# A change to a kernel

A Trainium2 kernel in Tile. Each change is traced through the code before it is run; then its result is given, and at the end why.

## The inputs

From the reference program:

~~~python
D_MODEL = 1024
BATCH = 1
SEQ = 256
DEPTH = 1
HEAD_DIM = 64
RWKV_HEADS = 8
RWKV_WIDTH = RWKV_HEADS * HEAD_DIM
MOBA_HEADS = 8
MOBA_WIDTH = MOBA_HEADS * HEAD_DIM
DECAY_LORA = 64
AAA_LORA = 64
GATE_LORA = 160
MOBA_BLOCK = 256
MOBA_TOPK = 3
Q_CHUNK = 64
ROT_DIM = HEAD_DIM // 4
ROPE_THETA = 500000.0
D_FF = 2816
CONV_WIDTH = 3
NORM_EPS = 1e-6
GN_EPS = 64e-5
N_BRANCH = 2
RWKV_IN = 3 * RWKV_WIDTH + DECAY_LORA + AAA_LORA + GATE_LORA
MOBA_IN = 3 * MOBA_WIDTH
GATE_IN = N_BRANCH * D_MODEL
IN_COLS = RWKV_IN + MOBA_IN + GATE_IN
kernel_name = 'hybrid_rwkv7_moba_convffn_block'
_drawn_inputs = setup_inputs
def setup_inputs(seed: int = 0) -> dict:
    key = jax.random.key(seed)
    ks = iter(jax.random.split(key, 32))
    L = DEPTH
    f32 = jnp.float32
    def nrm(shape, scale):
        return jax.random.normal(next(ks), shape, f32) * scale
    def unif(shape, lo, hi):
        return jax.random.uniform(next(ks), shape, f32, lo, hi)
    x = nrm((BATCH, SEQ, D_MODEL), 1.0)
    positions = jnp.broadcast_to(jnp.arange(SEQ, dtype=jnp.int32), (BATCH, SEQ))
    return {
        'x': x,
        'positions': positions,
        'norm1_g': 1.0 + nrm((L, D_MODEL), 0.02),
        'w_in': nrm((L, D_MODEL, IN_COLS), D_MODEL ** -0.5),
        'rwkv_mu': unif((L, RWKV_IN), 0.0, 1.0),
        'w_decay_up': nrm((L, DECAY_LORA, RWKV_WIDTH), 0.5 * DECAY_LORA ** -0.5),
        'decay_bias': unif((L, RWKV_WIDTH), -6.5, -1.5),
        'w_aaa_up': nrm((L, AAA_LORA, RWKV_WIDTH), 0.5 * AAA_LORA ** -0.5),
        'aaa_bias': nrm((L, RWKV_WIDTH), 0.1),
        'w_gate_up': nrm((L, GATE_LORA, RWKV_WIDTH), GATE_LORA ** -0.5),
        'rwkv_k_k': 0.85 + nrm((L, RWKV_WIDTH), 0.05),
        'rwkv_k_a': 1.0 + nrm((L, RWKV_WIDTH), 0.05),
        'rwkv_r_k': nrm((L, RWKV_HEADS, HEAD_DIM), 0.1),
        'rwkv_ln_g': 1.0 + nrm((L, RWKV_WIDTH), 0.02),
        'rwkv_ln_b': nrm((L, RWKV_WIDTH), 0.02),
        'q_norm_g': 1.0 + nrm((L, HEAD_DIM), 0.02),
        'k_norm_g': 1.0 + nrm((L, HEAD_DIM), 0.02),
        'w_branch_a': nrm((L, RWKV_WIDTH, D_MODEL), RWKV_WIDTH ** -0.5),
        'w_branch_b': nrm((L, MOBA_WIDTH, D_MODEL), MOBA_WIDTH ** -0.5),
        'w_out': nrm((L, D_MODEL, D_MODEL), D_MODEL ** -0.5),
        'norm2_g': 1.0 + nrm((L, D_MODEL), 0.02),
        'w_ffn_up': nrm((L, D_MODEL, 2 * D_FF), D_MODEL ** -0.5),
        'ffn_conv_w': nrm((L, CONV_WIDTH, D_FF), CONV_WIDTH ** -0.5),
        'ffn_conv_b': nrm((L, D_FF), 0.02),
        'w_ffn_down': nrm((L, D_FF, D_MODEL), D_FF ** -0.5),
    }
def setup_inputs(seed=0):
    import zlib
    import numpy as np
    out = dict(_drawn_inputs(seed))
    spreads = {}
    factors = {'norm1_g': 3.945,
     'w_decay_up': 8.0,
     'aaa_bias': 4.131,
     'rwkv_k_k': 30.566,
     'rwkv_k_a': 2.938,
     'rwkv_ln_g': 60.685,
     'rwkv_ln_b': 57.073,
     'q_norm_g': 29.251,
     'k_norm_g': 28.695,
     'norm2_g': 11.317,
     'ffn_conv_b': 16.134}
    for name, (base, spread) in spreads.items():
        noise = np.random.default_rng([zlib.crc32(name.encode()), seed]).standard_normal(out[name].shape)
        drawn = base * np.exp(spread * noise) if base else spread * noise
        out[name] = jnp.asarray(drawn.astype(out[name].dtype))
    for name, factor in factors.items():
        out[name] = (out[name] * factor).astype(out[name].dtype)
    return out
~~~

## The kernel

This version passes the check below. Parts that the changes do not touch are left out, as marked.

~~~python
import math
from contextlib import ExitStack
import numpy as np
import concourse.bass as bass
import concourse.tile as tile
from concourse import mybir
F32 = mybir.dt.float32
F32R = mybir.dt.float32r
I32 = mybir.dt.int32
AF = mybir.ActivationFunctionType
OP = mybir.AluOpType
AX = mybir.AxisListType
PSUM = bass.MemoryType.PSUM
DRAM = bass.MemoryType.DRAM
S = 256
D = 1024
H = 8
N = 64
CW = 512
DFF = 2816
RWKV_IN = 1824
MOBA0 = RWKV_IN
GATE0 = RWKV_IN + 3 * CW
ROT = 16
HALF = 8
NORM_EPS = 1e-6
GN_EPS = 64e-5
GATE_AT = 33
SLACK = {"chain": 1.7, "att": 1.4, "lv1": 2.5, "gn": 2.0}
DEC = math.exp(-0.5)
NEG = -3.0e38
def body(tc, x, positions, norm1_g, w_in, rwkv_mu, w_decay_up, decay_bias, w_aaa_up,
         aaa_bias, w_gate_up, k_k, k_a, r_k, ln_g, ln_b, q_norm_g, k_norm_g, w_branch_a,
         w_branch_b, w_out, norm2_g, w_up, conv_w, conv_b, w_down, out):
    nc = tc.nc
    act, dve, pool, pe = nc.scalar, nc.vector, nc.gpsimd, nc.tensor
    ctx = ExitStack()
    with ctx:
        cst = ctx.enter_context(tc.tile_pool(name="cst", bufs=1))
        wp = ctx.enter_context(tc.tile_pool(name="wp", bufs=1))
        sb = ctx.enter_context(tc.tile_pool(name="sb", bufs=1))
        ps = ctx.enter_context(tc.tile_pool(name="ps", bufs=1, space=PSUM))
        dr = ctx.enter_context(tc.tile_pool(name="dr", bufs=1, space=DRAM))
        joined = [False]
        NB4, NRAW, NHI, NLO = 10, 4, 4, 3
        def b8(name, shape):
            return sb.tile(shape, F32, name=name, tag="b8", bufs=5)
        def b4(name, shape=(128, 4, 256), dt=F32):
            return sb.tile(list(shape), dt, name=name, tag="b4", bufs=NB4)
        def by(name, shape=(128, 4, 256), dt=F32):
            return cst.tile(list(shape), dt, name=name, tag="by", bufs=4)
        def t1(name, shape=(128, 256), dt=F32):
            return sb.tile(list(shape), dt, name=name, tag="c1", bufs=8)
        def b2(name, shape, dt=F32):
            return sb.tile(shape, dt, name=name, tag="b2", bufs=9)
        def acc(name="acc"):
            return ps.tile([128, 512], F32, name=name, tag="acc", bufs=3)
        def chp(name="ch"):
            return ps.tile([128, 512], F32, name=name, tag="ch", bufs=3)
        def atp(name="at"):
            return ps.tile([128, 512], F32, name=name, tag="at", bufs=2)
        xr = x.rearrange("b s d -> (b s) d")
        def load_x():
            xs = []
            for t in range(2):
                xt = b4("x").rearrange("p a b -> p (a b)")
                for cs in (slice(0, 512), slice(512, 1024)):
                    nc.sync.dma_start(xt[:, cs], xr[t * 128:(t + 1) * 128, cs])
                xs.append(xt)
            return xs
        def rows(ap, n):
            return ap.rearrange("o d -> (o d)").rearrange("(n c) -> n c", c=128)
        p0 = t1("p0", (8, 128))
        p1 = t1("p1", (51, 128))
        mu1 = rwkv_mu[0]
        rk1 = r_k[0].rearrange("h n -> (h n)").rearrange("(n c) -> n c", c=128)
        x_sb = load_x()
        early = [b8("early", [128, 2, 1024]) for _ in range(2)]
        AR = b8("AR", [128, 16, 2, 64])
        ones = cst.tile([128, 512], mybir.dt.bfloat16, name="ones")
        idle = acc("idle")
        def keep_warm(n):
            for _ in range(n):
                pe.matmul(idle, ones[:, 0:128], ones, start=True, stop=True)
        jp = t1("jp", (128, 128), I32)
        jl = t1("jl", (128, 2, 64), I32)
        ident = cst.tile([128, 128], F32, name="ident")
        eps1 = cst.tile([128, 2], F32, name="eps1")
        warm = cst.tile([128, 1], F32, name="warm")
        gmask = cst.tile([128, 128], F32, name="gmask")
        bones = cst.tile([128, 128], F32, name="bones")
        bonr = cst.tile([128, 128], F32R, name="bonr")
        rowf = cst.tile([128, 1], F32, name="rowf")
        mhalf = cst.tile([128, 4], F32, name="mhalf")
        m16 = cst.tile([128, 64], F32, name="m16")
        m32 = cst.tile([128, 64], F32, name="m32")
        cmask = cst.tile([128, 128], F32, name="cmask")
        rst = cst.tile([128, 4 * S], mybir.dt.bfloat16, name="rst")
        def late_consts():
            pool.memset(rst, 1.0)
            pool.memset(rst.rearrange("p (c i) -> p c i", i=64)[:, :, 0:1], 0.0)
            pool.memset(mhalf, -0.5)
            pool.memset(bones, 0.0)
            for q in range(2):
# ... lines 105 to 115 left out
                    pool.memset(m32[32 * q:32 * q + 32, 0:32], 1.0)
        def masks():
            dve.tensor_reduce(rowf, ident.rearrange("p (a b c) -> p a b c", a=4, b=2)[:, :, 1, :],
                              axis=AX.XY, op=OP.add)
            dve.tensor_scalar(m16, m16, rowf, None, op0=OP.mult)
        par = cst.tile([128, 59], F32, name="par")
        cpar = cst.tile([128, 88], F32, name="cpar")
        G1, MU, DB, AB, KK_, KA, RK, LG, LB, G2 = 0, 8, 23, 27, 31, 35, 39, 43, 47, 51
        omm = cst.tile([128, 15], F32, name="omm")
        omka = cst.tile([128, 4], F32, name="omka")
        def late_params():
            pt = atp("pt")
            pe.transpose(pt[:, 0:51], p1, ident[:51, :51])
            dve.tensor_copy(par[:, 8:59], pt[:, 0:51])
            dve.tensor_scalar(omm, par[:, MU:MU + 15], -1.0, 1.0, op0=OP.mult, op1=OP.add)
            dve.tensor_scalar(omka, par[:, KA:KA + 4], -1.0, 1.0, op0=OP.mult, op1=OP.add)
        def col(i):
            return par[:, i:i + 1]
        wdu = cst.tile([128, CW], F32, name="wdu")
        cst.tile([128, 848], F32, name="gap")
        gqk = cst.tile([128, 2, 64], F32, name="gqk")
        posi = sb.tile([128, 2], I32, name="posi")
        loads, at_ = [], 0
        for r, n in ((mu1[0:1792].rearrange("(n c) -> n c", c=128), 14),
                     (bass.AP(tensor=mu1.tensor, offset=mu1.offset + 1792, ap=[[32, 1], [0, 4], [1, 32]]), 1),
                     (rows(decay_bias, 4), 4), (rows(aaa_bias, 4), 4), (rows(k_k, 4), 4), (rows(k_a, 4), 4),
                     (rk1, 4), (rows(ln_g, 4), 4), (rows(ln_b, 4), 4), (rows(norm2_g, 8), 8)):
            dst = p1[at_:at_ + n]
            loads.append((dst if at_ != 14 else dst.rearrange("n (r c) -> n r c", c=32), r))
            at_ += n
        loads += [(wdu[0:64], w_decay_up[0]), (wdu[64:128], w_aaa_up[0])]
        for i, g in enumerate((q_norm_g, k_norm_g)):
            loads.append((gqk[:, i], bass.AP(tensor=g.tensor, offset=g.offset, ap=[[0, 128], [1, 64]])))
        loads.append((posi, positions[0].rearrange("(t p) -> p t", p=128)))
        def small_loads(n):
            for _ in range(n):
                nc.gpsimd.dma_start(*loads.pop(0))
        last_exp = []
        trig = cst.tile([128, 2, 2, HALF], F32, name="trig")
        def rope_tables():
            ang = sb.tile([128, 2, 2, HALF], F32, name="ang")
            posf = sb.tile([128, 2], F32, name="posf")
            dve.tensor_copy(posf, posi)
            inv = sb.tile([128, HALF], F32, name="inv")
            fr = (500000.0 ** (-np.arange(HALF) / HALF)).astype(np.float32)
            for i in range(HALF):
                dve.memset(inv[:, i:i + 1], float(fr[i]))
            for t in range(2):
                dve.tensor_scalar(ang[:, 0, t], inv, posf[:, t:t + 1], None, op0=OP.mult)
            turns = sb.tile([128, 2, 2, HALF], F32, name="turns")
            MAGIC = 12582912.0
            dve.tensor_scalar(turns[:, 0], ang[:, 0], 1.0 / (2 * math.pi), None, op0=OP.mult)
            dve.tensor_scalar(turns[:, 1], turns[:, 0], 0.25, None, op0=OP.add)
            dve.tensor_scalar(turns, turns, MAGIC, None, op0=OP.add)
            dve.tensor_scalar(turns, turns, MAGIC, None, op0=OP.subtract)
            c1 = 6.28125
            c2 = float(np.float32(round((2 * math.pi - c1) * 2 ** 20) / 2 ** 20))
            c3 = 2 * math.pi - c1 - c2
            dve.tensor_copy(ang[:, 1], ang[:, 0])
            for c in (c1, c2, c3):
                dve.scalar_tensor_tensor(ang, turns, -c, ang, op0=OP.mult, op1=OP.add)
            dve.tensor_scalar(ang[:, 1], ang[:, 1], math.pi / 2, None, op0=OP.add)
            dve.tensor_scalar(ang, ang, 3.1415925, -3.1415925, op0=OP.min, op1=OP.max)
            with tc.issue_after(last_exp[0]):
                act.activation(trig, ang, AF.Sin)
        queue, raws, halves, ready = [], [], [], []
        nlo = [1]
        def load_next(first=False, into=None):
            if queue:
                ap = queue.pop(0)
                raw = wp.tile([128, 1024], F32, name="raw", tag="raw", bufs=NRAW) if into is None else into
                if ap is None:
                    nc.sync.dma_start(raw[:, 0:CW], w_gate_up[0, 0:128])
                    for r in range(4):
                        nc.sync.dma_start(raw[32 * r:32 * r + 32, CW:2 * CW], w_gate_up[0, 128:160])
                    raws.append((raw, 2, CW))
                    return
                k, c = ap.shape[1], ap.shape[2]
                rv = raw[:, :k * c].rearrange("p (k c) -> p k c", k=k)
                for ks in ((slice(0, 2), slice(2, 4)) if first else (slice(0, k),)):
                    nc.sync.dma_start(rv[:, ks], ap[:, ks])
                raws.append((raw, k, c))
        def spread(t, k, c):
            v = t[:, :k * c]
            if c >= 128:
                return v
            return v.rearrange("p (k c) -> p k c", k=k)[:, :, None, :].to_broadcast([128, k, 128 // c, c])
        def wide(t, k, c):
            v = t[:, :k * max(c, 128)]
            return v if c >= 128 else v.rearrange("p (k r c) -> p k r c", k=k, c=c)
        nhi = [0]
        def split_hi():
            if raws:
                nhi[0] += 1
                eng = dve if nhi[0] in (4, 5, 6) else act
                raw, k, c = raws.pop(0)
                hi = wp.tile([128, 1024], F32R, name="whi", tag="whi", bufs=NHI)
                if eng is act:
                    act.copy(wide(hi, k, c), spread(raw, k, c))
                else:
                    eng.tensor_copy(wide(hi, k, c), spread(raw, k, c))
                halves.append((raw, hi, k, c))
        def split_lo(eng=dve):
            if halves:
                raw, hi, k, c = halves.pop(0)
                n = k * max(c, 128)
                lo = wp.tile([128, 1024], F32R, name="wlo", tag="wlo", bufs=NLO)
                eng.tensor_tensor(wide(lo, k, c), spread(raw, k, c), wide(hi, k, c).bitcast(F32), op=OP.subtract)
                ready.append((hi[:, :n].rearrange("p (k c) -> p k c", k=k),
                              lo[:, :n].rearrange("p (k c) -> p k c", k=k)))
                nlo[0] += 1
                if not NRAW < nlo[0] <= NRAW + 4:
                    load_next()
        taken = [2]
        def weights(n=1):
            w = ready.pop(0)
            taken[0] += 1
            for _ in range(n):
                split_lo()
                split_hi()
            return w
        win = w_in[0].rearrange("(k p) c -> p k c", p=128)
        def run(gen):
            for _ in gen:
                pass
        def wst(o, n, xh, xl):
            nk, k0 = xh.shape[1], 0
            while k0 < nk:
                wh, wl = weights()
                kb = wh.shape[1]
                for m in range(n):
                    om, ms = o[:, m * 256:m * 256 + 256], slice(m * 128, m * 128 + 128)
                    for k in range(kb):
                        pe.matmul(om, wh[:, k, ms], xh[:, k0 + k], start=k0 + k + m == 0, stop=False,
                                  skip_group_check=True)
                        pe.matmul(om, wh[:, k, ms], xl[:, k0 + k], start=False, stop=False,
                                  skip_group_check=True)
                    for k in range(kb):
                        pe.matmul(om, wl[:, k, ms], xh[:, k0 + k], start=False,
                                  stop=k0 + k == nk - 1 and m == n - 1, skip_group_check=True)
                    yield 0.33 * kb, 0
                k0 += kb
        def xst(ps_, xh, xl, ahead=False):
            nk, k0 = xh.shape[1], 0
            kb = 1024 // ps_[0].shape[1]
            while k0 < nk:
                wh, wl = weights({nk - 2 * kb: 2, nk - kb: 0}.get(k0, 1) if ahead else 1)
                kb = wh.shape[1]
                for t in range(2):
                    ts = slice(t * 128, t * 128 + 128)
                    for k in range(kb):
                        K = k0 + k
                        pe.matmul(ps_[t], xh[:, K, ts], wh[:, k], start=K == 0, stop=False)
                        pe.matmul(ps_[t], xl[:, K, ts], wh[:, k], start=False, stop=False)
                    for k in range(kb):
                        K = k0 + k
                        pe.matmul(ps_[t], xh[:, K, ts], wl[:, k], start=False, stop=K == nk - 1)
                    yield 0.65 * kb, 0
                k0 += kb
        wb = [wa_[0].rearrange("(k p) c -> p k c", p=128) for wa_ in (w_branch_a, w_branch_b)]
        wo = w_out[0].rearrange("(k p) c -> p k c", p=128)
        wu = w_up[0].rearrange("(k p) c -> p k c", p=128)
        wd = w_down[0].rearrange("(k p) c -> p k c", p=128)
        def kh(ap, c0, n):
            kb = 1024 // n
            return [ap[:, k:k + kb, c0:c0 + n] for k in range(0, ap.shape[1], kb)]
        queue += kh(win, 1536, 256)
        for c, n in ((512, 256), (768, 256), (0, 256), (256, 256), (MOBA0, CW), (1024, 256), (1280, 256),
                     (MOBA0 + CW, CW), (GATE0 + D, 256), (MOBA0 + 2 * CW, CW), (GATE0 + D + 256, 256),
                     (GATE0 + D + 512, 256), (GATE0 + D + 768, 256)):
            queue += [win[:, k:k + 1, 1792:2336] for k in range(8)] if c == MOBA0 else kh(win, c, n)
        for j in range(4):
            queue += kh(win, GATE0 + 256 * j, 256)
        for br in (1, 0):
            for j in range(4):
                queue += kh(wb[br], 256 * j, 256)
        WCUT = (0, 512, 1024)
        for c0, c1 in zip(WCUT, WCUT[1:]):
            queue += kh(wo, c0, c1 - c0)
        for j in range(11):
            queue += kh(wu, 256 * j, 256) + kh(wu, DFF + 256 * j, 256)
            if j:
                queue += [wd[:, 2 * j - 2:2 * j - 1, :], wd[:, 2 * j - 1:2 * j, :]]
        queue += [wd[:, 20:21, :], wd[:, 21:22, :]]
        queue.insert(GATE_AT, None)
        hx = cst.tile([128, 4144], F32R, name="hx", tag="hx")[:, 48:4144]
        hx = hx.rearrange("p (k a s) -> p k a s", k=8, a=2)
        hh, hl = hx[:, :, 0], hx[:, :, 1]
        def first_steps():
            for i in range(NRAW):
                load_next(i == 0)
            for t in early:
                for i in range(2):
                    load_next(into=t[:, i])
            dve.memset(ones, 1.0)
            dve.memset(eps1[:, 0:1], NORM_EPS)
            dve.memset(eps1[:, 1:2], GN_EPS)
            keep_warm(8)
            nc.scalar.dma_start(p0, rows(norm1_g, 8))
            pool.iota(jp, pattern=[[1, 128]], base=0, channel_multiplier=-1)
            pool.tensor_scalar(ident, jp, 0.0, None, op0=OP.is_equal)
            for q in range(2):
                pool.iota(jl[64 * q:64 * q + 64], pattern=[[0, 2], [1, 64]], base=0, channel_multiplier=-1)
            small_loads(11)
            act.activation(warm, eps1[:, 0:1], AF.Sqrt)
            ss = sb.tile([128, 2, 2], F32, name="ss1")
            rs = sb.tile([128, 2], F32, name="rs1")
            pt = atp("pt")
            pts = [f("xt").rearrange("p (k t c) -> p k t c", k=2, t=2) for f in (acc, acc, chp, chp, chp, atp, atp)]
            def at(k):
                return pts[min(k, 6)][:, k // 7]
            for t in range(2):
                xn = [b2("xn1", [128, 512]) for _ in range(2)]
                for hf in range(2):
                    act.activation(xn[hf], x_sb[t][:, hf * 512:hf * 512 + 512], AF.Square,
                                   accum_out=ss[:, t, hf:hf + 1])
                    if hf == 0:
                        dve.tensor_scalar(ss[:, t, 0:1], ss[:, t, 0:1], 1.0 / D, NORM_EPS,
                                          op0=OP.mult, op1=OP.add)
                act.activation(rs[:, t:t + 1], ss[:, t, 1:2], AF.Sqrt, scale=1.0 / D, bias=ss[:, t, 0:1])
                dve.reciprocal(rs[:, t:t + 1], rs[:, t:t + 1])
                for hf in range(2):
                    src = x_sb[t][:, hf * 512:hf * 512 + 512]
                    if t and hf:
                        act.activation(xn[hf], src, AF.Copy, scale=rs[:, t:t + 1])
                    else:
                        dve.tensor_scalar(xn[hf], src, rs[:, t:t + 1], None, op0=OP.mult)
                if t == 0:
                    pe.transpose(pt[:, 0:8], p0, ident[:8, :8])
                    keep_warm(3)
                    dve.tensor_copy(par[:, 0:8], pt[:, 0:8])
                for k in range(8):
                    pe.transpose(at(k)[:, t], xn[k // 4][:, k % 4 * 128:k % 4 * 128 + 128], ident)
                if t == 0:
                    keep_warm(4)
            def high(k):
                act.activation(hh[:, k], at(k).rearrange("p t c -> p (t c)"), AF.Copy, scale=col(G1 + k))
            def low(k):
                dve.scalar_tensor_tensor(hl[:, k], at(k).rearrange("p t c -> p (t c)"), col(G1 + k),
                                         hh[:, k].bitcast(F32), op0=OP.mult, op1=OP.subtract)
            def tiles(nm):
                return wp.tile([128, 1024], F32R, name=nm, tag=nm, bufs=NHI if nm == "whi" else NLO)
            raw, _, _ = raws.pop(0)
            hi, lo = tiles("whi"), tiles("wlo")
            hs = [slice(i * 512, i * 512 + 512) for i in range(2)]
            dve.tensor_copy(hi[:, hs[0]], raw[:, hs[0]])
            pool.tensor_copy(hi[:, hs[1]], raw[:, hs[1]])
            for k in range(4):
                high(k)
            for i in range(2):
                pool.tensor_tensor(lo[:, hs[i]], raw[:, hs[i]], hi[:, hs[i]].bitcast(F32), op=OP.subtract)
            load_next()
            small_loads(len(loads))
            for k in range(4):
                low(k)
            raw1, k1, c1 = raws.pop(0)
            hi1 = tiles("whi")
            act.copy(hi1[:, hs[0]], raw1[:, hs[0]])
            dve.tensor_copy(hi1[:, hs[1]], raw1[:, hs[1]])
            halves.append((raw1, hi1, k1, c1))
            nhi[0] += 1
            for k in range(4, 8):
                high(k)
                low(k)
            split_lo()
            split_hi()
            split_lo()
            split_hi()
            p = acc()
            ws = [(hi.rearrange("p (k c) -> p k c", k=4), lo.rearrange("p (k c) -> p k c", k=4)), ready.pop(0)]
            def first(K, lo_, xx):
                w = ws[K // 4][lo_]
                for m in range(2):
                    pe.matmul(p[:, m * 256:m * 256 + 256], w[:, K % 4, m * 128:m * 128 + 128], xx[:, K],
                              start=not lo_ and K + m == 0 and xx is hh, stop=bool(lo_) and K == 7 and m == 1,
                              skip_group_check=True)
            def both(k0, k1):
                for K in range(k0, k1):
                    first(K, 0, hh)
                    first(K, 0, hl)
            both(0, 4)
            first(0, 1, hh)
            first(1, 1, hh)
            both(4, 6)
            first(2, 1, hh)
            first(3, 1, hh)
            both(6, 8)
            for K in range(4, 8):
                first(K, 1, hh)
            late_params()
            act.activation(warm, eps1[:, 0:1], AF.Sigmoid)
            late_consts()
            return p
        E = mybir.EngineType
        with tc.manual_schedule(engines={E.PE, E.Activation, E.DVE, E.Pool}):
            p = first_steps()
        def shift(dst, p, i):
            act.activation(dst, p, AF.Copy, scale=omm[:, i:i + 1])
            dve.scalar_tensor_tensor(dst[:, 1:S], p[:, 0:S - 1], col(MU + i), dst[:, 1:S],
                                     op0=OP.mult, op1=OP.add)
        def proj2():
            p = acc()
            yield from wst(p, 2, hh, hl)
            return p
        def now(gen):
            while True:
                try:
                    next(gen)
                except StopIteration as e:
                    return e.value
        xwa = t1("xwa")
        xg = b2("xg", [128, 2, S])
        shift(xwa, p[:, 0:256], 12)
        act.activation(xwa[0:64], xwa[0:64], AF.Tanh)
        shift(xg[:, 0], p[:, 256:512], 13)
        def flat(t):
            return t.rearrange("p a b -> p (a b)")
        def ch16(t):
            return t.rearrange("p a (c i) -> p (a c) i", i=64)
        def ch4(t):
            return t.rearrange("p a (c i) -> p a c i", i=64)
        def bsl(q):
            return slice(64 * (1 - q), 64 * (1 - q) + 64)
        def half(q):
            return slice(64 * q, 64 * q + 64)
        zs = {}
        done = {}
        xgs = []
        between = []
        yah = []
        PAR = ((0, half(0)), (1, half(1)))
        QA = ((0, 0), (1, 1), (0, 1), (1, 0))
        def gslot(ct, c=0):
            return 8 * (ct % 2) + 4 * (ct // 2) + c
        def proj4(nm, i0):
            z = b4("z" + nm)
            for j in range(2):
                p = yield from proj2()
                for i in range(2):
                    shift(z[:, 2 * j + i], p[:, i * 256:(i + 1) * 256], i0 + 2 * j + i)
                while between:
                    between.pop()()
            zs[nm] = z
        def need(nm, d):
            while nm not in d:
                yield 0, 0.5
        def settle(p):
            for q, hs in PAR:
                pe.matmul(p[hs, 256:320], ident[hs, hs], ident[hs, hs], start=True, stop=True)
        def chain():
# ... lines 466 to 479 left out
            L = by("L")
            dve.tensor_tensor_scan(flat(L), rst, flat(sg), 0.0, op0=OP.mult, op1=OP.add)
            e2, e3 = sg, L
            act.activation(flat(e2), flat(L), AF.Exp, scale=-DEC)
            last_exp.append(act.activation(flat(e3), flat(L), AF.Exp, scale=DEC).ins)
            for ct in range(4):
                act.activation(kp[:, ct], av[:, ct], AF.Identity, scale=col(KA + ct),
                               bias=omka[:, ct:ct + 1])
            PC = cst.tile([128, 4, 4], F32, name="PC")
# ... lines 489 to 493 left out
            for ct in range(4):
                act.activation(sq[:, ct], zk[:, ct], AF.Square, scale=col(KK_ + ct))
            yield 0, 4.5
            p = [chp("pss") for _ in range(2)]
# ... lines 498 to 526 left out
            KB = cst.tile([128, 2112], F32, name="KB", tag="KB")
            def kbv(q, a):
                return KB[:, 64 * q:64 * q + 2048].rearrange("p (u a i) -> p u a i", a=2, i=64)[:, :, a]
            def kb(q, u):
                return KB[half(q), 128 * u + 64 * q:128 * u + 64 * q + 128]
            dve.scalar_tensor_tensor(AR[:, :, 0, 1:64], ch16(kk)[:, :, 1:64], -1.0,
                                     ch16(e2)[:, :, 0:63], op0=OP.mult, op1=OP.mult)
            act.activation(AR[:, :, 0, 0], ch16(kk)[:, :, 0], AF.Copy, scale=-1.0)
            yield 0, 2.0
            bb = av
# ... lines 537 to 546 left out
            G = [b8(f"G{q}", [128, 16, 128]) for q in range(2)]
            d1 = dr.tile([128, 256], F32, name="d1")
            d2 = dr.tile([8, 2, 16, 256], F32, name="d2")
            Tb = sb.tile([128, 16, 16], F32, name="Tb")
            def banks(nm):
                return [[(chp if j else atp)(nm) for _ in range(2)] for j in range(2)]
# ... lines 553 to 580 left out
            with tc.issue_after(last_g):
# ... lines 582 to 584 left out
                act.copy(flat(bph), flat(bp))
                dve.tensor_tensor(flat(bpl), flat(bp), flat(bph).bitcast(F32), op=OP.subtract)
                act.copy(xgh[:, 0], xg[:, 0])
                dve.tensor_tensor(xgl, xg[:, 0], xgh[:, 0].bitcast(F32), op=OP.subtract)
            xgs.append(xgh)
            for q, hs in PAR:
                for b in range(4):
# ... lines 592 to 599 left out
            tmp = sb.tile([128, 64], F32, name="tmp")
# ... lines 601 to 609 left out
            X = b8("X", [128, 2, 16, 64])
            pool.memset(X, 0.0)
            def to_x(eng, side, x, us_, src):
                b = src[1]
                q0 = bsl(side).start + 16 * b
                eng.dma_start(X[q0:q0 + 16, x, us_, 16 * b:16 * b + 16],
                              d2[4 * src[0] + b, x, src[2]].rearrange("u (i n) -> i u n", i=16))
            for q in range(2):
                for b in range(4):
                    to_x(nc.sync, q, 0, slice(0, 16), (q, b, slice(0, 16)))
            for q in range(2):
                for b in range(4):
                    for a in range(2):
                        to_x((nc.sync, nc.gpsimd)[a], a, 1, slice(8 * q, 8 * q + 8), (q, b, slice(8 * a, 8 * a + 8)))
            yield from need("v", zs)
            zv = zs["v"]
            VU = b8("VU", [128, 4, 2, 4, 64])
# ... lines 627 to 647 left out
            def bank(nm):
                return chp(nm).rearrange("p (u n) -> p u n", u=8)
            def level(side, w, v):
                return v.rearrange("p u (b c) -> p u b c", c=2 * w)[:, :, :, side * w:side * w + w]
            def half_bank(nm, w, pool_=chp):
                return pool_(nm)[:, 0:256].rearrange("p (u b c) -> p u b c", u=8, c=w)
            def zeros():
                P = [b2("P", [128, 8, 64]) for _ in range(2)]
                for t in P:
                    pool.memset(t, 0.0)
                return P
            def below(w):
                p = [half_bank("pp", w) for _ in range(2)]
                for i in range(8):
                    for q, a in QA:
                        u = 8 * a + i
                        pe.matmul(p[q][bsl(a), i], G[q][bsl(q), u, 0:64], level(0, w, X[bsl(q), 0, u:u + 1])[:, 0],
                                  start=True, stop=True)
                return p
            def masked(P, p, mk, w):
                m = level(0, w, mk[:, None, :])
                dve.tensor_tensor(level(0, w, P), p, m.to_broadcast([128, 8, 32 // w, w]), op=OP.mult)
            def added(side, g, p, w):
                v = level(side, w, X[:, side, 8 * g:8 * g + 8])
                dve.tensor_tensor(v, v, p, op=OP.add)
            def plain(P, w):
                p = [half_bank("px", w) for _ in range(2)]
                for i in range(8):
                    for q, a in QA:
                        pe.matmul(p[a][bsl(q), i], X[bsl(a), 1, 8 * q + i], level(0, w, P[q][bsl(a), i:i + 1])[:, 0],
                                  start=True, stop=True)
                return p
            def turned_(q, P, w):
                p = [half_bank("px", w, f) for f in (chp, acc)]
                for i in range(8):
                    for a in range(2):
                        u = 8 * q + i
                        pe.matmul(p[i % 2][bsl(a ^ i % 2), i // 2], P[bsl(a), i],
                                  level(1, w, X[bsl(a), 1, u:u + 1])[:, 0], start=True, stop=True)
                return p
            def crossed(q, p, w):
                v = level(1, w, X[:, 1, 8 * q:8 * q + 8:2])
                dve.tensor_tensor(v, v, p[0][:, 0:4], op=OP.add)
                for a in range(2):
                    v = level(1, w, X[bsl(a), 1, 8 * q + 1:8 * q + 8:2])
                    dve.tensor_tensor(v, v, p[1][bsl(1 - a), 0:4], op=OP.add)
# ... lines 694 to 700 left out
            for j in range(2):
# ... lines 702 to 714 left out
                for i in range(2):
                    ct = 2 * j + i
                    pgi = pg[:, i * 256:i * 256 + 256]
                    act.activation(A1[:, ct], pgi, AF.Copy, scale=col(LG + ct))
                    dve.scalar_tensor_tensor(bon[:, ct], bon[:, ct], col(LB + ct), pgi,
                                             op0=OP.add, op1=OP.mult)
            A2 = bon
            yield 0, 2.8
            P = zeros()
# ... lines 724 to 747 left out
            def group_norm():
                for c in range(4):
# ... lines 750 to 752 left out
                    st = sb.tile([128, 3, 4], F32, name="st", tag="st", bufs=2)
# ... lines 754 to 759 left out
                    dve.tensor_reduce(st[:, 1], sq2, axis=AX.X, op=OP.add)
                    marks.append(dve.tensor_scalar(st[:, 1], st[:, 1], N * GN_EPS, None, op0=OP.add))
                    pool.tensor_tensor(st[:, 2], st[:, 1], mhalf, op=OP.pow)
                    yield 0, 1.6
# ... lines 764 to 778 left out
                    act.copy(yah_[:, :, cs], yf)
                    dve.tensor_tensor(yal[:, :, cs], yf, yah_[:, :, cs].bitcast(F32), op=OP.subtract)
                    yield 0.5, 2.0
            threads.insert(1, ["gn", group_norm(), 0.0])
            joined[0] = True
            St = None
            for c in range(4):
                pb_ = [chp("pb").rearrange("p (b a n) -> p b a n", b=4, a=2) for _ in range(2)]
                pz, pu, py = ([p[:, b] for p in pb_] for b in range(3))
                if St is not None:
                    for j in range(2):
                        for q, a in QA:
# ... lines 791 to 798 left out
                    for q in range(2):
                        zadd = dve.tensor_tensor(Z0[:, q, c], pz[q], Z0[:, q, c], op=OP.add)
                    zadds.append(zadd)
                    yield 0.8, 2.0
                for j in range(2):
                    for q, a in QA:
                        pe.matmul(pu[a][bsl(q), j], X[bsl(a), 1, 8 * q + 4 * j + c], Z0[bsl(a), q, c, j],
                                  start=St is None and j == 0, stop=False, skip_group_check=True)
                for a in range(2):
                    act.copy(VU[bsl(0), c, 0, a:4:2], pu[a][bsl(0)])
                    dve.tensor_copy(VU[bsl(1), c, 1, a:4:2], pu[a][bsl(1)])
                yield 0.6, 2.3
                if c < 3:
# ... lines 812 to 817 left out
                    pcb = PC[:, :, c][:, :, None].to_broadcast([128, 4, 64])
                    if St is None:
                        firsts.append(dve.tensor_tensor(Sn, pS[:, 0:4], pcb, op=OP.mult))
                    else:
                        dve.tensor_tensor(Sn, pS[:, 0:4], St, op=OP.add)
# ... lines 823 to 839 left out
        def finish_qk(ps_, i, t):
# ... lines 841 to 848 left out
            r2 = sb.tile([128, 8], F32, name="r2", tag="r2", bufs=2)
            dve.tensor_reduce(r2, s2.rearrange("p (h n) -> p h n", h=8), axis=AX.X, op=OP.add)
            act.activation(r2, r2, AF.Sqrt, scale=1.0 / N, bias=eps1[:, 0:1])
            dve.reciprocal(r2, r2)
            nh = 8 // len(ps_)
# ... lines 854 to 858 left out
            ro = sb.tile([128, 4, 8, HALF], F32, name="ro", tag="ro", bufs=2)
# ... lines 860 to 865 left out
            dve.tensor_tensor(ro[:, 3], y1, sn, op=OP.mult)
            dve.tensor_tensor(y1, ro[:, 0], ro[:, 1], op=OP.subtract)
            dve.tensor_tensor(y2, ro[:, 2], ro[:, 3], op=OP.add)
        def flat3(t):
            return t.rearrange("p h n -> p (h n)")
        def attention():
            qkT = []
            for i in range(2):
# ... lines 874 to 882 left out
                yield (0.6, 4.2) if i == 0 else (0.6, 1.0)
                qkT.append(dT)
            qT, kT = qkT
            sc0 = by("sc", (128, 8, 128))
            sc1 = cst.tile([128, 2112], F32, name="sc1", tag="KB")[:, 0:2048].rearrange("p (h k) -> p h k", k=256)
# ... lines 888 to 902 left out
            def softmax(t, j, nh, sc):
                nk = 128 * (t + 1)
                mx = sb.tile([128, nh], F32, name="mx", tag="mx", bufs=2)
                most = dve.tensor_reduce(mx, sc, axis=AX.X, op=OP.max)
                dve.tensor_scalar(mx, mx, -0.125, None, op0=OP.mult)
                sm = sb.tile([128, nh], F32, name="sm", tag="sm", bufs=3)
                for h in range(nh):
                    act.activation(sc[:, h], sc[:, h], AF.Exp, scale=0.125, bias=mx[:, h:h + 1],
                                   accum_out=sm[:, h:h + 1])
                sums.append(sm)
                return most
            def normed(i, behind, also):
                t, j, nh, sc = parts[i]
                with tc.issue_after(behind.ins), tc.issue_after(also.ins):
                    dve.reciprocal(sums[i], sums[i])
                    dve.tensor_tensor(sc, sc, sums[i][:, :, None].to_broadcast([128, nh, 128 * (t + 1)]), op=OP.mult)
            def turned_w(t, j, nh, sc):
                pTs = [b2("pT", [128, 512]) for _ in range(2)]
                pp = [atp("ppt").rearrange("p (g i c) -> p g i c", g=2, i=4) for _ in range(2)]
                for g in range(2):
                    for i in range(4):
                        h, b = g * nh // 2 + i // (t + 1), i % (t + 1)
                        for q, hs in PAR:
                            pe.transpose(pp[q][:, g, i], sc[hs, h, b * 128:b * 128 + 128], ident[hs, hs])
                for g in range(2):
                    for q in range(2):
                        act.copy(pTs[g].rearrange("p (i q c) -> p i q c", i=4, q=2)[:, :, q], pp[q][:, g])
                return pTs
            def weighted(t, pTs):
                po = (atp if t else acc)("po").rearrange("p (i c) -> p i c", i=4)
                for ct in range(4):
                    for b in range(t + 1):
                        for q, hs in PAR:
                            n = (2 * ct + q) * (t + 1) + b
                            pe.matmul(po[hs, ct], qkv[2][:, b, 2 * ct + q],
                                      pTs[n // 4][:, n % 4 * 128:n % 4 * 128 + 128],
                                      start=ct + b == 0, stop=ct == 3 and b == t, skip_group_check=True)
                hv = ybh[:, :, t * 128:t * 128 + 128]
                act.copy(hv, po)
                dve.tensor_tensor(ybl[:, :, t * 128:t * 128 + 128], po, hv.bitcast(F32), op=OP.subtract)
            for i, part in enumerate(parts):
                scores(*part)
# ... lines 945 to 966 left out
        def gates(br, j):
            if j % 2 == 0:
                gt2 = b4("gt", (128, 2, 512))
                gts[br][j:j + 2] = gt2[:, 0], gt2[:, 1]
            p = yield from proj2()
            tanhs.append(act.activation(gts[br][j], p, AF.Tanh, scale=0.5).ins)
        mhl = []
        def branch(br, yh, yl):
            for j in range(4):
# ... lines 976 to 979 left out
                if br == 0:
                    mh, ml = mhl
                    dve.tensor_tensor(gt, gt, gts[1][j], op=OP.add)
                    hv = mh[:, 2 * j:2 * j + 2].rearrange("p a c -> p (a c)")
                    act.activation(hv, gt, AF.Copy, scale=0.5)
                    dve.scalar_tensor_tensor(ml[:, 2 * j:2 * j + 2].rearrange("p a c -> p (a c)"),
                                             gt, 0.5, hv.bitcast(F32), op0=OP.mult, op1=OP.subtract)
        def bulk():
            yield from proj4("k", 4)
            yield from proj4("r", 0)
            def attention_input(i):
                qkv.append(b4("qkv", (128, 2, 8, 64)))
                ps_ = [acc(), acc()]
                yield from xst(ps_, hh, hl)
                for t in range(2):
                    finish_qk([ps_[t]], i, t)
            def queries():
                qkv.append(b4("qkv", (128, 2, 8, 64)))
                pa, pb = [acc(), acc()], chp("pq")
                for k in range(8):
# ... lines 1000 to 1011 left out
                def turn():
                    p = chp("pxg")
                    for t in range(2):
                        pe.transpose(p[:, t * 128:t * 128 + 128], xt[:, t].rearrange("p a c -> p (a c)"), ident)
                    shift(xg[:, 1], p[:, 0:256], 14)
                between.append(turn)
                for t in range(2):
                    finish_qk([pa[t][:, 32:288], pb[:, t * 256:t * 256 + 256]], 0, t)
            def gate_input():
                while not xgs:
                    yield 0, 0.5
                xgh = xgs[0]
                with tc.issue_after(tanhs[0]):
                    act.activation(xg[:, 1], xg[:, 1], AF.Tanh, scale=0.5)
                act.activation(xgh[:, 1], xg[:, 1], AF.Copy, scale=0.5, bias=0.5)
                dve.tensor_scalar(xg[:, 1], xg[:, 1], 0.5, 0.5, op0=OP.mult, op1=OP.add)
                for r in (32, 96):
                    ws = slice(r, r + 32)
                    dve.tensor_tensor(xgh[ws, 1], xg[ws, 1], xgh[ws, 1].bitcast(F32), op=OP.subtract)
            while not last_exp:
                yield 0, 0.5
# ... lines 1033 to 1049 left out
        while threads:
            th = next((h for h in threads if h[2] <= now_t), None)
            if th is None:
                th = min(threads, key=lambda h: h[2])
                now_t = th[2]
# ... lines 1055 to 1064 left out
        p2 = t1("p2", (88, 128))
        nc.gpsimd.dma_start(p2[0:66], conv_w[0].rearrange("w (n c) -> (w n) c", c=128))
        nc.gpsimd.dma_start(p2[66:88], rows(conv_b, 22))
        mhl += [sb.tile([128, 8, S], F32R, name=n, tag="b8", bufs=5) for n in ("mh", "ml")]
        run(branch(0, *yah))
        mh, ml = mhl
        hx = cst.tile([128, 4144], F32R, name="hx", tag="hx")[:, 0:4096]
# ... lines 1072 to 1074 left out
        ss = sb.tile([128, 2, 2], F32, name="ss2")
        rs = sb.tile([128, 2], F32, name="rs2")
        rsb = t1("rsb")
        def turned(k0, k1):
            for k in range(k0, k1, 2):
                p = (chp if k < 6 else atp)("xt").rearrange("p (k t c) -> p k t c", k=2, t=2)
                for t in range(2):
                    for i in range(2):
                        pe.transpose(p[:, i, t], x_sb[t][:, (k + i) * 128:(k + i) * 128 + 128], ident)
                for i in range(2):
                    pk = p[:, i].rearrange("p t c -> p (t c)")
                    a = act.activation(hh[:, k + i], pk, AF.Copy, scale=col(G2 + k + i)).ins
                    d = dve.scalar_tensor_tensor(hl[:, k + i], pk, col(G2 + k + i), hh[:, k + i].bitcast(F32),
                                                 op0=OP.mult, op1=OP.subtract).ins
                pool.tensor_copy(h2[k // 4][:, k % 4:k % 4 + 2], hh[:, k:k + 2].bitcast(F32))
            return a, d
        for i, (c0, c1) in enumerate(zip(WCUT, WCUT[1:])):
            cs = slice(c0, c1)
            ps_ = [acc()[:, 0:c1 - c0] for _ in range(2)]
            run(xst(ps_, mh, ml, c1 == D))
            for t in range(2):
                dve.tensor_tensor(x_sb[t][:, cs], x_sb[t][:, cs], ps_[t], op=OP.add)
            mid = turned(c0 // 128, c1 // 128)
            with tc.issue_after(mid[0]):
                for t in range(2):
                    junk = b2("junk", [128, 512])
                    act.activation(junk[:, 0:c1 - c0], x_sb[t][:, cs], AF.Square, accum_out=ss[:, t, i:i + 1])
        def token_scale():
            rx = t1("rx2", (128, 2, 128))
            p = chp("prs")
            for t in range(2):
                dve.tensor_reduce(rs[:, t:t + 1], ss[:, t], axis=AX.X, op=OP.add)
            act.activation(rs, rs, AF.Sqrt, scale=1.0 / D, bias=eps1[:, 0:1])
            dve.reciprocal(rs, rs)
            dve.tensor_copy(rx, rs[:, :, None].to_broadcast([128, 2, 128]))
# ... lines 1110 to 1128 left out
        def summed(dst, p):
            dve.tensor_reduce(dst, p.rearrange("p (a s) -> p s a", a=2), axis=AX.X, op=OP.add)
# ... lines 1131 to 1145 left out
        for j in range(11):
# ... lines 1147 to 1159 left out
            for m in range(2):
                n = 2 * j + m
                pm = an[:, m]
                cv = t1("cv")
                act.activation(cv, pm, AF.Identity, scale=cpar[:, 44 + n:45 + n],
                               bias=cpar[:, 66 + n:67 + n])
                dve.scalar_tensor_tensor(cv[:, 1:S], pm[:, 0:S - 1], cpar[:, 22 + n:23 + n], cv[:, 1:S],
# ... lines 1167 to 1169 left out
                act.activation(cv, cv, AF.Gelu)
                cvs.append(cv)
            pb = up(atp)
            for m in range(2):
# ... lines 1174 to 1177 left out
                act.copy(hb[:, 0, m], cv)
                dve.tensor_tensor(hb[:, 1, m], cv, hb[:, 0, m].bitcast(F32), op=OP.subtract)
            prev.append((j, hb))
            if len(prev) == 2:
                down(*prev.pop(0))
        of = out.rearrange("b s d -> (b s) d")
        j, hb = prev.pop(0)
        ws = [weights(), weights()]
        pre, last = t1("pre"), acc()[:, 0:256]
# ... lines 1187 to 1205 left out
_INS = ['x', 'positions', 'norm1_g', 'w_in', 'rwkv_mu', 'w_decay_up', 'decay_bias', 'w_aaa_up',
# ... lines 1207 to 1209 left out
def kernel(**inputs):
# ... lines 1211 to 1214 left out
    for name in _INS:
        a = np.ascontiguousarray(inputs[name])
        arrays[f"in_{name}_dram"] = a
        args.append(nc.dram_tensor(f"in_{name}_dram", a.shape, mybir.dt.from_np(a.dtype),
                                   kind="ExternalInput").ap())
    args.append(nc.dram_tensor("out_0_dram", (1, S, D), F32, kind="ExternalOutput").ap())
    with tile.TileContext(nc) as tc:
# ... lines 1222 to 1225 left out
~~~

## The check

Each version is built for the chip and then run in the instruction-level simulator with its race detector on. The run must end, and the outputs must be finite and agree with the reference within bounds. A version can fail by a data race, a semaphore race, a deadlock, NaN or inf, wrong values, a read of memory that it has not written, or a refusal by the build. The simulator fills memory that was never written with NaN and refuses most reads of bytes that still belong to an earlier tile. Tile gives a tile its slot at its first write; tiles of one tag take their slots in the order in which the code first writes them, while other ready work may be reordered; a deadlock over slots is found when the kernel is built. The race detector takes semaphore waits and drains, with what follows from them, as order. Queue order serves between TensorE's matmuls and transposes, except in the row-tile case below; on another engine it does not order a compute instruction's write after an earlier compute instruction's read, whatever the distance. It also counts as data races, when nothing orders them, two engines on one PSUM bank and 32-partition quadrant, reads included; two matmuls from different row tiles of one tiling mode into one bank and quadrant; and two Pool instructions in which different Q7 cores both read or both write the same 16 partitions, the cores being counted from each operand's start partition. A wait on an engine's compute instruction covers its earlier compute instructions. Most reads of SBUF or PSUM bytes last written under another tensor's name are refused, padding included.

## Change 1, to the kernel above

~~~diff
--- before.py
+++ after.py
@@ -26,6 +26,7 @@
 NORM_EPS = 1e-6
 GN_EPS = 64e-5
 GATE_AT = 33
+DMA_LO = {12, 15, 18}
 SLACK = {"chain": 1.7, "att": 1.4, "lv1": 2.5, "gn": 2.0}
 DEC = math.exp(-0.5)
 NEG = -3.0e38
@@ -214,13 +215,19 @@
                     act.copy(wide(hi, k, c), spread(raw, k, c))
                 else:
                     eng.tensor_copy(wide(hi, k, c), spread(raw, k, c))
-                halves.append((raw, hi, k, c))
+                lo = None
+                if nhi[0] + 1 in DMA_LO:
+                    lo = wp.tile([128, 1024], F32R, name="wlo", tag="wlo", bufs=NLO)
+                    act.activation(lo, raw, AF.Copy, scale=-1.0)
+                    nc.gpsimd.dma_start(lo, raw, accum_op=OP.add)
+                halves.append((raw, hi, lo, k, c))
         def split_lo(eng=dve):
             if halves:
-                raw, hi, k, c = halves.pop(0)
+                raw, hi, lo, k, c = halves.pop(0)
                 n = k * max(c, 128)
-                lo = wp.tile([128, 1024], F32R, name="wlo", tag="wlo", bufs=NLO)
-                eng.tensor_tensor(wide(lo, k, c), spread(raw, k, c), wide(hi, k, c).bitcast(F32), op=OP.subtract)
+                if lo is None:
+                    lo = wp.tile([128, 1024], F32R, name="wlo", tag="wlo", bufs=NLO)
+                    eng.tensor_tensor(wide(lo, k, c), spread(raw, k, c), wide(hi, k, c).bitcast(F32), op=OP.subtract)
                 ready.append((hi[:, :n].rearrange("p (k c) -> p k c", k=k),
                               lo[:, :n].rearrange("p (k c) -> p k c", k=k)))
                 nlo[0] += 1
@@ -372,7 +379,7 @@
             hi1 = tiles("whi")
             act.copy(hi1[:, hs[0]], raw1[:, hs[0]])
             dve.tensor_copy(hi1[:, hs[1]], raw1[:, hs[1]])
-            halves.append((raw1, hi1, k1, c1))
+            halves.append((raw1, hi1, None, k1, c1))
             nhi[0] += 1
             for k in range(4, 8):
                 high(k)
~~~

### Trace

1. The diff, hunk by hunk.
- Hunk 1 adds `DMA_LO = {12, 15, 18}`.
- Hunk 2, `split_hi`: for selected blocks it takes a `wlo` tile (F32R, `NLO` = 3 slots). ScalarE writes `-raw` into it, then a GpSimd DMA accumulates `raw` (F32, tag `raw`, 4 slots, or a view of `early`) onto it. The `halves` tuple gains `lo`.
- Hunk 2, `split_lo`: the allocation and subtract are skipped when `lo` exists.
- Hunk 3: `first_steps` appends `None` for `lo`.
No PSUM tile and no explicit semaphore is touched.

2. Which blocks are selected? Queue entry 0 is split by hand without counting. Entry 1 does `nhi[0] += 1`, giving 1. Each `split_hi` then pops the next raw and increments, so `nhi` equals the queue index. `nhi[0] + 1 in DMA_LO` selects entries 11, 14, 17.
`kh(win, c, 256)` has `kb` = 4 over 8 k-tiles, so two entries per call. Entries 0-1 are column 1536, 2-3 are 512, 4-5 are 768, 6-7 are 0, 8-9 are 256. Entries 10-17 are `win[:, k:k + 1, 1792:2336]` with k = 1, c = 544. Entries 18-21 are `kh(win, 1024, 256)` and 1280. `GATE_AT` = 33 lies later and shifts nothing. So entries 11, 14 and 17 are all blocks of k*c = 544 columns.

3. Which buffer holds each? The loads in order:
- `first_steps` loads 0-3 into raw slots and 4-7 into `early` views (`into=t[:, i]`). The `load_next()` after the first split loads entry 8.
- `nlo` starts at 1. The `split_lo` of entry 1 gives `nlo` = 2 and loads 9. Entry 2 gives 3 and loads 10. Entry 3 gives 4 and loads 11.
- Entries 4-7 give `nlo` 5-8, and `NRAW < nlo[0] <= NRAW + 4` skips the load.
- Entry 8 gives 9 and loads 12. Entry 9 loads 13, entry 10 loads 14, and entry 13 loads 17.
Entries 11, 14 and 17 are therefore fresh `wp.tile([128, 1024], F32, name="raw", ...)` tiles. The raw tag has seen tiles for entries 0, 1, 2, 3, 8, 9, 10 before entry 11, so its 4 slots are all in reuse.

4. What is written into entry 11's tile? `rv = raw[:, :k * c]`, and `nc.sync.dma_start(rv[:, ks], ap[:, ks])` with `ks = slice(0, 1)`. That writes columns 0:544, which is 2176 of 4096 bytes per partition. Columns 544:1024 receive no write under this tile.
The passing reads respect this. `spread(raw, k, c)` returns `t[:, :k * c]` for c ≥ 128, and `wide` returns `t[:, :k * max(c, 128)]`, both 544 columns.

5. What do the new lines read? `act.activation(lo, raw, AF.Copy, scale=-1.0)` names the whole `raw`, [128, 1024], without `spread`. Do columns 544:1024 hold this tile's data? No printed line writes them. The slot was last filled by an earlier raw tile, for example entry 2 or 3, each a full k = 4, c = 256 load of 1024 columns. If it was entry 10's slot instead, the tail still stems from a tile before it.
The activation thus reads 480 columns × 4 B = 1920 bytes per partition that still belong to an earlier tile, and the check refuses such a read. `nc.gpsimd.dma_start(lo, raw, accum_op=OP.add)` reads the same tail afterwards. The fault holds on every schedule once `split_hi` reaches `nhi` = 11. It repeats at entries 14 and 17.
The consumers take only `lo[:, :n]` with n = 544, so the tail would never reach a matmul. The refusal falls at the read itself, so that gives no cover.

6. Is entry 11 reached? After `first_steps`, `ready` = [2] and `halves` = [3]. A `weights()` call that pops entry j runs `split_lo` of j+1 and `split_hi` of j+2. `proj4("k")` consumes 2-5 and `proj4("r")` consumes 6-9. The pop of 9 runs `split_lo` 10 and `split_hi` 11, so the read is traced within `proj4("r")`, which is printed. The body of `queries` is left out, and the finding does not depend on it.

7. Slots of `wlo`: can the earlier allocation deadlock the build? At the pop of 9 the code writes lo10 (DVE), then lo11 (ACT). Before the change lo11 came one pop later.
- The live tiles are lo9, whose matmuls follow, plus lo10 and lo11. That is 3, equal to `NLO`.
- lo11 needs lo8's slot. lo8's readers are the matmuls traced before this pop, which depend on nothing later.
- At the pop of 10, `split_lo` allocates nothing. At the pop of 11, lo12 needs lo9's slot, which is long released.
- Entries 14 and 17 follow the same pattern: at the pop of 12 the live tiles are lo12, lo13 and lo14.
Write order within the tag stays 10, 11, 12. No cycle forms for single-step pops, and `weights(2)` appears only under `ahead`, at `wo`, far past 17.

8. The raw slot release. Entry 11's readers are now the hi copy, the activation and the DMA, in place of the DVE subtract. `load_next` in `split_lo` still runs, because `nlo[0] += 1` is outside the new `if`. The next load into that slot waits on the tile's release, which covers the DMA read. The removed subtract was also a reader of `hi`, but only as a consumer, and the matmuls keep their own dependence on the hi copy.

9. Legality of the new operands.
- ScalarE writing F32R has a printed counterpart in `act.activation(hh[:, k], ..., AF.Copy, scale=...)`, and SBUF to SBUF Copy with an immediate scale is legal.
- The Trainium skill, DMA: Bandwidth & Descriptors, gives accumulate and cast to the GpSimd queue only and states that a float32r destination always casts. The DMA is issued from `nc.gpsimd`, the right queue for both.
- Whether accumulate combined with a cast into F32R builds, the Trainium skill does not say. A refusal remains possible but unproven.
- 128 partitions × 4 KiB contiguous rows is a small descriptor count.

10. Order and values. The same page warns that an accumulating DMA beside another access of the same bytes loses writes. Here the ACT write of `lo`, the DMA and the PE reads are all accesses to one tile, and Tile places semaphores between them. On ScalarE the neighbour is `act.copy` of hi, since `nhi` is not in (4, 5, 6). It only reads the same `raw`, and it writes a different tile. In columns 0:544, lo = round(-raw) + raw, which equals raw − hi if the rounding is symmetric in sign. The intent is a correct result, not a probe.

11. Weighing. The over-read of `raw[:, 544:1024]` at entry 11 is certain on every schedule and follows from printed lines. A build refusal of the accumulating cast would come earlier, but it is only possible. The slot and ordering questions closed in steps 7, 8 and 10. The forecast is a refused read of an earlier tile's bytes at `act.activation(lo, raw, ...)`.

Verdict before the run: it reads memory that it has not written, or goes out of bounds (chance of passing: 4 in 100).

### Result

The version read memory that it had not written, or went out of bounds.

~~~text
RuntimeError: Attempt to read data for sbuf tensor raw_356 (id: 64) accessed memory that's potentially conflicting with
  - raw_115 (line 187, 
~~~

## Trying a fix

Step 5 found it: `raw_356` is the tile read whole, `raw_115` an earlier tile of the tag, and 187 the line of the `raw = wp.tile(...)` call. The cut message names no column. Both added lines need the loaded 544-column views.

~~~diff
--- before.py
+++ after.py
@@ -219,6 +219,6 @@
                 if nhi[0] + 1 in DMA_LO:
                     lo = wp.tile([128, 1024], F32R, name="wlo", tag="wlo", bufs=NLO)
-                    act.activation(lo, raw, AF.Copy, scale=-1.0)
-                    nc.gpsimd.dma_start(lo, raw, accum_op=OP.add)
+                    act.activation(wide(lo, k, c), spread(raw, k, c), AF.Copy, scale=-1.0)
+                    nc.gpsimd.dma_start(wide(lo, k, c), spread(raw, k, c), accum_op=OP.add)
                 halves.append((raw, hi, lo, k, c))
         def split_lo(eng=dve):
~~~

For entries 11, 14 and 17, `wide` and `spread` both give `[:, :544]`, exactly what the load wrote and what the matmuls take from `lo`. No tile or slot is added, and the build already got past the accumulating DMA. What remains is its arithmetic: if the DMA rounded `raw` to F32R before the add, `lo` would be near zero and the values could miss the bounds. A hidden race is less likely. A pass is expected. Chance of passing: 79 in 100.

The patched version passed the check.

The run confirms that with both operands cut to the loaded 544 columns no refused read remains, and the output stays within bounds; the patched version was not run on a chip. The patch cures the fault. It keeps the three selected blocks, the negated copy and the accumulating DMA, and gives up only the copying of columns that no matmul takes. No other printed line of the change needs mending. The two edited lines were run together, so neither is proven alone.

## Why change 1 failed

The check refuses most reads of bytes that still belong to an earlier tile, this activation's among them, whether or not the result is used later. A `raw` tile owns only what its own load wrote, `raw[:, :k * c]`; its slot does not clear the rest. In the kernel before the change, `spread` limited the reads of these blocks to those columns.

By the code, only the checker objects: the stale tail lands in `lo[:, 544:1024]`, and matmuls take `lo[:, :n]` with n = 544.

The trace in hindsight. Step 5 decided it, resting on the index count of step 2 and the load count of step 3. The slot owners named in step 5 were examples.

The doubt in step 9 is settled for the build: an accumulating GpSimd DMA from F32 into F32R was accepted, since the failure came in the simulator. The build also found no `wlo` slot deadlock, as step 7 concluded, though its count past entry 9 assumed single pops in the left-out `queries`. The sign-symmetric rounding in step 10 was an assumption. The patched version keeps the negated copy and the accumulating DMA from `raw`, and meets the bounds in the simulator. That shows the values are good enough, not that each `lo` equals the subtract's result bit for bit.

To carry over. When a new instruction names a whole staging tile from a rotating tag, list the blocks that the selecting indices pick and compare each block's loaded width (`k * c`) with the width the instruction reads.
